# A change to a kernel

A Trainium2 kernel in raw Bass. Each change is traced through the code before it is run; then its result is given, and at the end why.

## The inputs

From the reference program:

~~~python
D_MODEL = 1024
BATCH = 1
SEQ = 256
DEPTH = 2
HEAD_DIM = 64
NA_HEADS = 8
DIFF_HEADS = 4
GQA_Q_HEADS = 8
GQA_KV_HEADS = 2
BRANCH_WIDTH = 512
N_BRANCHES = 3
D_FF = 2816
GRID_W = 64
NA_WIN_ROWS = 8
NA_WIN_COLS = 16
WINDOW = 128
BLOCK = 128
T5_BUCKETS = 32
T5_MAX_DIST = 128
T5_HEADS = DIFF_HEADS + GQA_Q_HEADS
NEG_INF = -1e30
EPS = 1e-6
PROJ_SPLITS = (
    NA_HEADS * HEAD_DIM, NA_HEADS * HEAD_DIM, NA_HEADS * HEAD_DIM,
    DIFF_HEADS * 2 * HEAD_DIM, DIFF_HEADS * 2 * HEAD_DIM, DIFF_HEADS * 2 * HEAD_DIM,
    GQA_Q_HEADS * HEAD_DIM, GQA_KV_HEADS * HEAD_DIM, GQA_KV_HEADS * HEAD_DIM,
)
W_IN_COLS = sum(PROJ_SPLITS)
PROJ_OFFSETS = tuple(sum(PROJ_SPLITS[:i + 1]) for i in range(len(PROJ_SPLITS) - 1))
CHUNK = 64
N_MEM = 256
N_A_LAYERS = DEPTH // 2
N_B_LAYERS = DEPTH - N_A_LAYERS
MAIN_WIDTH = 3 * D_MODEL // 4
MEM_WIDTH = D_MODEL // 4
MIX_WIDTH = MAIN_WIDTH + MEM_WIDTH
HG_HEAD_DIM = 128
HG_HEADS = MAIN_WIDTH // HG_HEAD_DIM
MEM_HEADS = 4
def setup_inputs(seed=0):
    out = dict(first_inputs(seed))
    for name, value in second_inputs(seed + 1).items():
        if name != "x":
            out[name + "_2"] = value
    return out
def setup_inputs(seed=0):
    import zlib
    import numpy as np
    out = dict(_drawn_inputs(seed))
    spreads = {}
    factors = {'b_gate': 8.0,
     'na_rpb': 3.627,
     'diff_subln_g': 3.693,
     'gqa_sink': 8.0,
     'ffn1_norm_2': 4.724,
     'mix_norm_2': 3.891,
     'mem_norm_2': 8.0,
     'mem_q_gain_2': 8.0,
     'mem_k_gain_2': 8.0,
     'hgrn_o_gain_2': 5.566,
     'fox_q_gain_2': 25.037,
     'kv_norm_2': 8.0,
     'fox_f_bias_2': 5.952,
     'fox_k_gain_2': 21.96,
     'ffn2_norm_2': 5.561}
    for name, (base, spread) in spreads.items():
        noise = np.random.default_rng([zlib.crc32(name.encode()), seed]).standard_normal(out[name].shape)
        drawn = base * np.exp(spread * noise) if base else spread * noise
        out[name] = __import__('jax').numpy.asarray(drawn.astype(out[name].dtype))
    for name, factor in factors.items():
        out[name] = (out[name] * factor).astype(out[name].dtype)
    return out
~~~

## The kernel

This version passes the check below. Parts that the changes do not touch are left out, as marked.

~~~python
import math
from contextlib import ExitStack
import numpy as np
import concourse.bass as bass
from concourse import mybir
F32 = mybir.dt.float32
F32R = mybir.dt.float32r
ALU = mybir.AluOpType
ACT = mybir.ActivationFunctionType
AX_X = mybir.AxisListType.X
P = 128
D_MODEL = 1024
SEQ = 256
DEPTH = 2
D_FF = 2816
KT = D_MODEL // P
FT = D_FF // P
TT = SEQ // P
HD = 64
# ... lines 20 to 22 left out
GRID_W = 64
RING = 4
SLOT = 16 * P
# ... lines 26 to 30 left out
R_BG, R_LB, R_HG, R_SUB, R_MQ, R_MK, R_FQ, R_FK, R_FB, R_BOTH, R_EPS = 0, 48, 54, 55, 57, 59, 61, 62, 63, 64, 72
# ... lines 32 to 50 left out
    first = np.clip(col - 8, 0, GRID_W - 16)
# ... lines 52 to 76 left out
        self.fill = [0] * 8
        self.o = 0
        self.link = 0
# ... lines 80 to 91 left out
def mixed_transformer(nc, A, C, out):
# ... lines 93 to 131 left out
    HEADS = 6
# ... lines 133 to 137 left out
        before = [("sums", j - 1, 0)] if j else []
# ... lines 139 to 168 left out
    with ExitStack() as ctx:
        def sb(name, shape, dt=F32):
            return ctx.enter_context(nc.sbuf_tensor(name, shape, dt))
        def sem(name):
            return ctx.enter_context(nc.semaphore(name))
        ring_base = (nc.sbuf_base + 31) // 32 * 32
        sb("weights", [P, RING * SLOT + 8])
        raw = nc.alloc_sbuf_tensor_at("raw", [P, RING, SLOT], F32, offset=ring_base)
        wlo = nc.alloc_sbuf_tensor_at("wlo", [P, RING, SLOT], F32R, offset=ring_base)
        whi = sb("whi", [P, RING, SLOT], F32R)
        xT = sb("xT", [P, KT, SEQ])
# ... lines 180 to 182 left out
        tick = sb("tick", [P, 2])
        accT = sb("accT", [P, 2, 2, SEQ])
# ... lines 185 to 188 left out
        memk = sb("memk", [P, DEPTH, 2, SEQ])
# ... lines 190 to 213 left out
        K = 1024
# ... lines 215 to 255 left out
        hS = at("hS", 54 * K + 256, [P, TT, P])
        hdiag = at("hdiag", 75 * K + 512, [P, TT, HD])
        hcross = at("hcross", 55 * K + 256, [P, P])
# ... lines 259 to 276 left out
        ps = ctx.enter_context(nc.psum_tensor("ps", [P, 8, 512], F32))
# ... lines 278 to 283 stand in the diff
        acc_copied = sem("acc_copied")
        summed = sem("summed")
        acc_free = sem("acc_free")
        z_post = sem("z_post")
        gate_done = sem("gate_done")
        x_ready = sem("x_ready")
# ... lines 290 to 296 left out
        filled = [sem(f"filled{i}") for i in range(8)]
        drained = [sem(f"drained{i}") for i in range(8)]
# ... lines 299 to 302 left out
        hx_ready, hs_ready = sem("hx_ready"), sem("hs_ready")
        ho_sq, ho_lo, ho_rs, ho_n = sem("ho_sq"), sem("ho_lo"), sem("ho_rs"), sem("ho_n")
        hl_hi, seg_ready = sem("hl_hi"), sem("seg_ready")
        hs_half, hn_rs, hn_mul, hg_mul = sem("hs_half"), sem("hn_rs"), sem("hn_mul"), sem("hg_mul")
# ... lines 307 to 316 left out
        mk_sq, mk_rs = sem("mk_sq"), sem("mk_rs")
        small_exp = sem("small_exp")
# ... lines 319 to 324 stand in the diff
        vecs = [(0, R_NORM, 0, A["norm_g"].rearrange("l j (k p) -> (l j k) p", p=P)),
# ... lines 326 to 367 left out
        def _(sp):
            n = Place()
            def load(g, r, src):
# ... lines 371 to 377 stand in the diff
                if kind not in SLOTS:
                    continue
                if kind == "ffn":
# ... lines 381 to 384 left out
                    ring_loop(sp, FT // 2, pair)
# ... lines 386 to 388 left out
                else:
                    for s in range(SLOTS[kind]):
                        load(n.g + s, (n.g + s) % RING, slot_sources(kind, arg[0] if arg else 0, s))
                        if kind == "start" and s == 2:
                            sp.dma_start(natl[:, 1], A["x"][0].rearrange("(t p) d -> p t d", p=P)).then_inc(nat_in[1], 16)
                            sp.dma_start(cst[:, C_BLK:C_SEG], C[:, C_BLK:C_SEG]).then_inc(cst_in, 16)
                        if kind == "start" and s == 3:
                            sp.dma_start(hot[:, :], C[:, C_HOT:C_END]).then_inc(hot_in, 16)
                n.g += SLOTS[kind]
            sp.wait_ge(blk_ready, 1)
            for k in range(4):
                for q in range(4):
                    dst = bass.AP(out.tensor, k * P + 32 * q, [[D_MODEL, 32], [32 * D_MODEL, SEQ // 32], [1, 32]])
                    sp.dma_start(dst, oblk[32 * q:32 * q + 32, k, :].rearrange("p (c j) -> p c j", j=32)).then_inc(out_sem, 16)
            rows_of = out[0].rearrange("(t p) d -> p t d", p=P)
            for pair in range(2):
                part_ = slice(SEQ * pair, SEQ * pair + SEQ)
                for t, done in ((1, o_high), (0, o_low)):
                    sp.wait_ge(done, pair + 1)
                    sp.dma_start(rows_of[:, t, 512 + SEQ * pair:512 + SEQ * pair + SEQ], onat[:, t, part_]).then_inc(out_sem, 16)
            sp.wait_ge(out_sem, 16 * (16 + 2 * TT))
        @block.gpsimd
        def _(pool):
# ... lines 412 to 436 left out
            for kind, *arg in PLAN:
                if kind == "mix":
                    l = arg[0]
                    for u, (what, j, _) in enumerate(MIX_UNITS):
                        for c in range(1 if what == "diff" else 2):
# ... lines 442 to 457 left out
                            else:
                                head = j - 4 if what == "diff" else 4 + 2 * (j - 8) + c
# ... lines 460 to 477 left out
        def _(pe):
# ... lines 479 to 612 left out
            for kind, *arg in PLAN:
                if kind == "start":
# ... lines 615 to 660 left out
                    def later_vectors():
                        pe.wait_ge(x_ready, 4)
# ... lines 663 to 679 left out
                elif kind == "ffn":
# ... lines 681 to 695 left out
                        for m in range(2):
                            slot(n.g + 2 + 2 * i + m, n.g + 2 + 2 * j + m, n.e + 2 + 2 * i + m, n.e + m, h)
# ... lines 698 to 711 stand in the diff
                        return ps[:, 2 * ((n.e + nt // 2) % 2) + nt % 2 if nt < 4 else nt, :]
                    for s in range(FT // 2):
                        weights(n.g + s)
                        r = (n.g + s) % RING
                        if s == 0:
                            for m in range(2):
                                pe.wait_ge(summed, n.e - 1 + m)
                                for k in range(4):
# ... lines 720 to 722 left out
                                    last = product([down(nt) for nt in nts], r, [k * 512 + nt * P for nt in nts], act[:, k, :],
                                                   k == 0, False)
                        elif s == 5:
                            pe.wait_ge(act_lo, FT // 2 * (n.f + 1))
                            for nt in range(0, KT, 2):
# ... lines 728 to 736 stand in the diff
                                                   nt >= 4 and kk == 0, nt < 4 and kk == 1)
                                if nt < 4:
                                    last.then_inc(down_done, 1)
# ... lines 740 to 746 stand in the diff
                                                   act[:, 16 + kk, :], False, kk == 3)
                                if nt == 0:
                                    last.then_inc(down_done, 1)
                        else:
                            for kk in range(4):
                                k = 4 * (s % 6) + kk if s < 5 else 4 * (s - 6) + kk
                                if s < 5 and k % 2 == 0:
# ... lines 754 to 762 stand in the diff
                                    gate_totals()
                        last.then_inc(slot_done, 1)
# ... lines 765 to 767 left out
                elif kind == "mix":
                    e0 = n.e
                    turned_fill = {}
                    def logits(b):
                        pe.wait_ge(acc_free, e0 + {"na": 4, "diff": 10, "gqa": 15}[BATCHES[b][0][0]])
                        for i in range(2):
                            u = 2 * b + i
                            keys = kdup[:, (u - 8) // 2, :] if u >= 8 else qk[:, u, 1, :]
                            for c in range(2):
                                rows_ = slice(HD * c, HD * c + HD)
# ... lines 778 to 1151 left out
        def _(act_e):
# ... lines 1153 to 1160 left out
            def split(g, gr):
                if isinstance(g, int) and g >= TOTAL:
                    return
                act_e.wait_ge(raw_in[gr % RING], 4 * g + (16 - 4 * (gr % RING)))
                if not isinstance(g, int) or g >= RING:
                    act_e.wait_ge(slot_done, g - (RING - 1))
                fn(whi[:, gr % RING, :], raw[:, gr % RING, :], ACT.Copy).then_inc(hi_done, 1)
# ... lines 1168 to 1204 left out
            def token_out(g, bank, dst, scales):
# ... lines 1206 to 1208 left out
                last.then_inc(acc_copied, 1)
            def rsqrt(dst, srcs, width, drains, done):
                load_roots()
                for b, (d, src) in zip(drains, srcs):
                    act_e.wait_ge(filled[b], n.fill[b])
                    fn(d, src, ACT.Ln, bias=epsc[:, 0:1], scale=1.0 / width).then_inc(drained[b], 1)
# ... lines 1215 to 1230 left out
            def rows_out(dst, src, b=6, scale=1.0):
                n.use(b)
                act_e.wait_ge(filled[b], n.fill[b])
                fn(dst, src, ACT.Copy, scale=scale).then_inc(drained[b], 1)
# ... lines 1235 to 1240 left out
            for kind, *arg in PLAN:
                if kind == "start":
# ... lines 1243 to 1247 left out
                    def mem_pair(l, j):
# ... lines 1249 to 1251 left out
                        for i in range(2):
                            k = 2 * j + i
# ... lines 1254 to 1274 stand in the diff
                    copy_out(0, 0, 0, 0)
                    token_sums(0, range(1, 2))
                    token_sums(1)
                    load_roots()
                    fn(ssq[:, :], ssq[:, :], ACT.Ln, bias=epsc[:, 0:1], scale=1.0 / D_MODEL).then_inc(ssq_done, 1)
# ... lines 1280 to 1284 left out
                    guard[0] = (acc_free, 1)
# ... lines 1286 to 1289 left out
                    guard[0] = (acc_free, 3)
# ... lines 1291 to 1298 left out
                    act_e.wait_ge(acc_free, 3)
                    fn(qm[:, 1], memk[:, 1], ACT.Square).then_inc(mk_sq, 1)
# ... lines 1301 to 1308 left out
                elif kind == "norm":
                    act_e.wait_ge(slot_done, n.g)
# ... lines 1311 to 1513 left out
                elif kind == "hgrn":
                    def head(what, hh, t):
                        if what == "turn":
                            n.use(2)
                            act_e.wait_ge(filled[2], n.fill[2])
                            fn(hlh[:, hh % 2].rearrange("p a n -> p (a n)"), ps[:, 2, 0:SEQ], ACT.Copy).then_inc(hl_hi, 1)
                        elif what == "decay":
                            if table[0] == "sigmoid":
                                load_roots()
                            for b in range(2):
                                n.use(4 + b)
                                act_e.wait_ge(filled[4 + b], n.fill[4 + b])
                                if t == b == 0:
                                    act_e.wait_ge(lf_done, hh // 2 + 1)
                                    fn(hX[:, hh % 2, 0, :], hlf[:, hh // 2 % 2, hh % 2, :], ACT.Exp)
                                l0 = 4 if t else 1
                                fn(hX[:, hh % 2, l0:4 * t + 4, b * P:(b + 1) * P],
                                   ps[:, 4 + b, 0:(4 * t + 4 - l0) * P].rearrange("p (a n) -> p a n", n=P),
                                   ACT.Exp).then_inc(drained[4 + b], 1)
# ... lines 1533 to 1540 stand in the diff
                            act_e.wait_ge(filled[b], n.fill[b])
                            root = hroot if hh // 2 == 1 else sq[:, 6:8, :]
                            if hh == 4:
                                act_e.wait_ge(hn_mul, 1)
                            fn(sq[:, hh, :], ps[:, b, P:3 * P], ACT.Copy)
                            fn(root[:, hh % 2, :], ps[:, b, P:3 * P], ACT.Square).then_inc(drained[b], 1)
                        else:
                            root = hroot if hh == 1 else sq[:, 6:8, :]
                            flat = root[:, :, :].rearrange("p a n -> p (a n)")
                            b = norm_bank(hh)
                            n.use(b)
                            rsqrt(flat, [(flat, ps[:, b, :])], P, [b], hn_rs)
                    def mem(what, u):
# ... lines 1554 to 1566 left out
                        elif what == "values":
                            act_e.wait_ge(filled[MEM_VALUES], n.use(MEM_VALUES))
                            fn(yh[:, 6:8, 0:SEQ], ps[:, MEM_VALUES, :].rearrange("p (a n) -> p a n", a=2), ACT.Copy).then_inc(y_hi, 1)
                    def turn_at(s, p):
                        for what, z in hgrn_order(s)[p]:
                            if what != "head":
# ... lines 1573 to 1579 stand in the diff
                    for s in range(13):
                        if s < 2:
                            split(n.g + s + 2, n.g + s + 2)
                        if s == 0:
# ... lines 1584 to 1589 stand in the diff
                        def logs():
                            act_e.wait_ge(f_gate, hp + 1)
                            fn(hlf[:, hp % 2], hlf[:, hp % 2], ACT.Ln).then_inc(lf_done, 1)
# ... lines 1593 to 1600 stand in the diff
                            fn(dst, t, ACT.Sigmoid if part == 0 else ACT.Tanh).then_inc(z_post, 1)
                            table[0] = "sigmoid" if part == 0 else "tanh"
# ... lines 1603 to 1741 left out
        def _(dve):
            n = Place()
            v = nc.vector
            def link(ins):
                n.link += 1
                ins.then_inc(dve_link, 1)
                dve.wait_ge(dve_link, n.link)
            def split(g, gr):
                if isinstance(g, int) and g >= TOTAL:
                    return
                dve.wait_ge(hi_done, g + 1)
                v.tensor_tensor(wlo[:, gr % RING, :], raw[:, gr % RING, :], whi[:, gr % RING, :].bitcast(F32), ALU.subtract)\
                    .then_inc(lo_done, 1)
            def acc(er):
                return ps[:, 2 * (er % 2):2 * (er % 2) + 2, 0:SEQ]
            def add_up(dst, c, e, er, cr=None, scaled=True, root=None):
                dve.wait_ge(acc_copied, c + 1)
                v.tensor_tensor(dst, acc(er), accT[:, (c if cr is None else cr) % 2], ALU.add).then_inc(summed, 1)
                dve.wait_ge(summed, e + 1)
                if not scaled:
                    return
                if root is None:
                    dve.wait_ge(rstd_ready, n.n)
                v.tensor_tensor(dst, dst, rstd2 if root is None else root, ALU.mult).then_inc(acc_free, 1)
            def token_taken(c, e):
                dve.wait_ge(acc_copied, c + 1)
                dve.wait_ge(summed, e)
                v.memset(tick[:, 0:1], 0.0).then_inc(summed, 1)
                dve.wait_ge(acc_free, e)
                v.memset(tick[:, 1:2], 0.0).then_inc(acc_free, 1)
# ... lines 1772 to 1778 left out
            def sum_squares(j, weighted=False):
                n.squares += 1
                dve.wait_ge(sq_ready, n.squares)
                if weighted:
                    for i in range(2):
                        k = 2 * j + i
                        if j == 0:
                            ins = v.tensor_scalar(sqw[:, i, :], sq[:, k, :], gain(1, R_BOTH + k), None, ALU.mult)
                        else:
                            ins = v.scalar_tensor_tensor(sqw[:, i, :], sq[:, k, :], gain(1, R_BOTH + k), sqw[:, i, :], ALU.mult, ALU.add)
# ... lines 1789 to 1804 left out
            def small_vectors():
# ... lines 1806 to 1831 left out
                for l in range(DEPTH):
                    lam_init = 0.8 - 0.6 * math.exp(-0.3 * l)
                    link(v.tensor_tensor(lamw[:, l, 4:5], lamw[:, l, 3:4], lamw[:, l, 2:3], ALU.subtract))
                    link(v.tensor_scalar(lamw[:, l, 4:5], lamw[:, l, 4:5], -lam_init, None, ALU.add))
            for kind, *arg in PLAN:
                if kind == "start":
# ... lines 1838 to 1845 left out
                    def take(j):
                        dve.wait_ge(nat_turned, 4 + j + 1)
                        v.tensor_copy(xT[:, 2 * j:2 * j + 2, :].rearrange("p a n -> p (a n)"), ps[:, 4 + j, :]).then_inc(x_ready, 1)
                    dve.wait_ge(gm_turned, 1)
                    v.tensor_copy(gmem[:, :], ps[:, 3, 0:16]).then_inc(gm_in, 1)
# ... lines 1851 to 1860 stand in the diff
                        mem_pair(0, j)
                    quarter(0, 0)
                    mem_pair(0, 3)
                    for q in range(1, 4):
                        quarter(0, q)
                    for q in range(4):
                        quarter(1, q)
# ... lines 1868 to 1870 left out
                    dve.wait_ge(acc_copied, 1)
                    v.tensor_tensor(memk[:, 0], acc(0), accT[:, 0], ALU.add).then_inc(summed, 1)
# ... lines 1873 to 1877 left out
                    for i in range(4):
# ... lines 1879 to 1884 stand in the diff
                    v.tensor_copy(rstd[:, 0:SEQ], ps[:, 3, SEQ:]).then_inc(rstd_ready, 1)
                    n.n = 1
                    dve.wait_ge(rstd_ready, 1)
                    rstdm2 = bass.AP(rstdm[:, :].tensor, rstdm[:, :].offset, [rstdm[:, :].ap[0], [0, 2], [1, SEQ]])
# ... lines 1889 to 1902 stand in the diff
                    n.use(5)
                    dve.wait_ge(filled[5], 1)
                    v.scalar_tensor_tensor(t5s[0:12, :], ps[0:12, 5, :], 1.0 / SCALE, hot[0:12, 512:1024],
                                           ALU.mult, ALU.add).then_inc(t5_done, 1)
# ... lines 1907 to 1909 left out
                    token_taken(3, 3)
# ... lines 1911 to 1923 left out
                elif kind == "ffn":
# ... lines 1925 to 1928 left out
                    def pair(i, j):
                        g, gr = n.g + 2 * i, n.g + 2 * j
                        add_up(b1, n.c + 2 * i + 1, n.e + 2 * i + 1, n.e + 1, n.c + 1)
                        dve.wait_ge(acc_free, n.e + 2 * i + 2)
# ... lines 1933 to 1947 left out
                    if arg[0] == 6:
                        dve.wait_ge(fz_log, 3)
                        v.tensor_tensor_scan(fz[:, 0, :], fz[:, 2, :], fz[:, 1, :], 0.0, ALU.add, ALU.subtract).then_inc(fl_ready, 1)
# ... lines 1951 to 1954 left out
                    def gate_rows(heads):
                        for hh in heads:
                            ins = v.scalar_tensor_tensor(fb[:, 0, hh, :], fb[:, 1, hh, :], fdn[:, 1, hh:hh + 1], caus[:, 0, :],
# ... lines 1958 to 1966 left out
                    for s in range(FT // 2):
# ... lines 1968 to 1986 left out
                        if arg[0] == 4 and 1 <= s <= 4:
                            dve.wait_ge(final_rstd, 1)
                            for k in (2 * s - 2, 2 * s - 1):
                                ins = v.scalar_tensor_tensor(xT[:, k, :], xT[:, k, :], gain(0, R_FINAL + k), rstdf[:, :],
                                                             ALU.mult, ALU.mult)
                            ins.then_inc(x_ready, 1)
                            n.x += 1
# ... lines 1994 to 2005 stand in the diff
                                else:
                                    dve.wait_ge(slot_done, n.g + s + 1)
                                b = 2 * ((n.e + j) % 2) if j < 2 else 2 * j
                                x2 = xT[:, 2 * j:2 * j + 2, :]
                                t = accT[:, j % 2]
                                link(v.scalar_tensor_tensor(t, ps[:, b:b + 2, SEQ:], 0.5, x2, ALU.mult, ALU.add))
                                v.scalar_tensor_tensor(x2, ps[:, b:b + 2, 0:SEQ], 0.5, t, ALU.mult, ALU.add).then_inc(x_ready, 1)
                            if arg[0] == 7 and s == 5:
                                dve.wait_ge(x_ready, n.x + 2)
                                v.transpose(oblk[:, :, :].rearrange("p k n -> p (k n)"), xT[:, 0:4, :].rearrange("p k n -> p (k n)")).then_inc(blk_ready, 1)
# ... lines 2016 to 2023 left out
                elif kind == "mix":
                    l = arg[0]
                    turned_last = {}
                    def reduce(b):
                        for i in range(2):
                            kind, j, _ = BATCHES[b][i]
                            for c in range(2):
# ... lines 2031 to 2046 left out
                                for a in range(TT):
                                    ins = v.tensor_tensor_reduce(Lmix[:, i, c, a, :], ps[:, bank, a * SEQ:(a + 1) * SEQ], toeplitz(r, a),
                                                                 -SCALE, 3e38, ALU.add, ALU.min, m[:, a:a + 1])
                                ins.then_inc(drained[bank], 1)
                                if kind == "gqa":
                                    head = 2 * (j - 8) + c
# ... lines 2053 to 2056 left out
                    def scale(b):
                        for i in range(2):
# ... lines 2059 to 2067 left out
                            for c in range(1 if kind == "diff" else 2):
                                for a in range(TT):
                                    ins = v.tensor_scalar(Lmix[:, i, c, a, :], Lmix[:, i, c, a, :], r[:, c, a:a + 1], None, ALU.mult)
                            if kind == "diff":
                                link(ins)
                                for a in range(TT):
                                    ins = v.scalar_tensor_tensor(Lmix[:, i, 0, a, :], Lmix[:, i, 1, a, :], r[:, 1, a:a + 1],
# ... lines 2075 to 2176 left out
                elif kind == "out":
# ... lines 2178 to 2223 left out
                    if arg[0] == 3:
                        dve.wait_ge(summed, n.e + 4)
                        v.memset(ssum[:, 0, 0, :], 0.0).then_inc(acc_free, 11)
# ... lines 2227 to 2229 left out
                elif kind == "hgrn":
                    def head(what, hh, t):
# ... lines 2232 to 2237 left out
                        elif what == "decay":
# ... lines 2239 to 2244 left out
                            for lv in range(4 * t, 4 * t + 4):
                                w = 1 << lv
                                if lv == 0:
                                    v.tensor_tensor(hX[:, hh % 2, 0, :], hX[:, hh % 2, 0, :], hq[:, hh, :], ALU.mult)
                                    continue
                                d = hX[:, hh % 2, lv, :].rearrange("p (b s j) -> p b s j", s=2, j=w)
                                kq = bass.AP(flat.tensor, flat.offset, [flat.ap[0], [2 * w, P // w], [6 * SEQ + w, 2], [1, w]])
                                ins = v.tensor_tensor(d, d, kq, ALU.mult)
                            ins.then_inc(hx_ready, 1)
                        elif what == "scores":
# ... lines 2255 to 2258 left out
                            v.tensor_copy(hS[0:HD, a:a + m, HD:], ps[0:HD, 6 + a:6 + a + m, 7 * HD:])
# ... lines 2260 to 2262 left out
                            ins = v.tensor_reduce(hdiag[:, a:a + m, :], hmul[:, a:a + m, :].rearrange("p t (l n) -> p t n l", l=7), AX_X, ALU.add)
                            if m == TT:
                                ins.then_inc(drained[top], 1)
                                dve.wait_ge(drained[top], n.fill[top])
# ... lines 2267 to 2279 stand in the diff
                            n.use(sums_bank(hh))
                        else:
                            n.use(norm_bank(hh))
                    def normed(p):
                        dve.wait_ge(hn_rs, p + 1)
                        root = hroot if p == 1 else sq[:, 6:8, :]
                        pair = sq[:, 2 * p:2 * p + 2, :]
                        v.scalar_tensor_tensor(pair, pair, gain(1, R_HG), root[:, :, :], ALU.mult, ALU.mult).then_inc(hn_mul, 1)
                    def mem(what, u):
# ... lines 2289 to 2299 left out
                        elif what == "scale":
# ... lines 2301 to 2304 left out
                            for c in range(2):
                                for a in range(TT):
                                    ins = v.tensor_scalar(Lh[:, u, c, a, :], Lh[:, u, c, a, :], r[:, c, a:a + 1], None, ALU.mult)
                            ins.then_inc(p_ready, 1)
# ... lines 2309 to 2319 left out
                    def turn_at(s, p):
                        for what, z in hgrn_order(s)[p]:
                            if what != "head":
                                mem(what, z)
                            else:
                                for w in head_work(z):
                                    head(*w)
                    def y_gates(p):
                        dve.wait_ge(z_post, n.post0 + 7 + p)
                        gate = hg[:, 2 * p:2 * p + 2, :]
                        link(v.scalar_tensor_tensor(gate, gate, 1.0, accT[:, p % 2], ALU.add, ALU.mult))
                    def y_gated(p):
                        pair = sq[:, 2 * p:2 * p + 2, :]
                        dve.wait_ge(hn_mul, p + 1)
                        v.tensor_tensor(pair, pair, hg[:, 2 * p:2 * p + 2, :], ALU.mult).then_inc(hg_mul, 1)
                    def y_lower(p):
# ... lines 2336 to 2338 left out
                        v.tensor_tensor(yb[:, :, SEQ:], sq[:, 2 * p:2 * p + 2, :], yb[:, :, 0:SEQ].bitcast(F32), ALU.subtract)\
# ... lines 2340 to 2346 stand in the diff
                            v.memset(hS[HD:, :, 0:HD], 0.0)
                            split(n.g + 2, n.g + 2)
                        for p in range(3):
                            if s > 2:
                                split_at(s, p)
                            turn_at(s, p)
# ... lines 2353 to 2362 stand in the diff
                        src = ps[:, 2 * s:2 * s + 2, 0:SEQ] if s < 2 else ps[:, s % 2, :].rearrange("p (a n) -> p a n", a=2)
                        if s == 11:
                            turn_at(s, 3)
                        dve.wait_ge(slot_done, n.g + s + 1)
# ... lines 2367 to 2369 left out
                        if s and part == 1:
# ... lines 2371 to 2373 left out
                            last.then_inc(summed, 1)
                        elif part >= 2 and s:
                            v.scalar_tensor_tensor(dst, src, 0.5, rstd2, ALU.mult, ALU.mult).then_inc(summed, 1)
                        else:
                            v.tensor_tensor(dst, src, rstd2, ALU.mult).then_inc(summed, 1)
# ... lines 2379 to 2384 left out
                        if part == 2 and s:
                            dve.wait_ge(z_post, n.post)
                            q_ = hq[:, 2 * hp:2 * hp + 2, :]
                            link(v.scalar_tensor_tensor(q_, q_, 1.0, t, ALU.add, ALU.mult))
# ... lines 2389 to 2392 left out
                        if s and part == 0:
                            dve.wait_ge(z_post, n.post)
                            for i in range(2):
                                hh = 2 * hp + i
                                link(v.tensor_scalar(t[:, i, :], t[:, i, :], lbc[:, 3, hh:hh + 1], lbc[:, 2, hh:hh + 1],
                                                     ALU.mult, ALU.add))
                            v.tensor_scalar(hk[:, 2 * hp:2 * hp + 2, :], t, -1.0, 1.0, ALU.mult, ALU.add)
                            v.tensor_scalar(hlf[:, hp % 2], t, 1e-18, None, ALU.max).then_inc(f_gate, 1)
                        if s == 1:
                            qk_norm(hqm[:, :, :], gain(1, R_MQ))
# ... lines 2403 to 2409 stand in the diff
                            split_at(s, 3)
                    normed(2)
                    y_gated(2)
                    v.memset(ssum[:, 0, 0, :], 0.0).then_inc(acc_free, 13)
# ... lines 2414 to 2418 left out
                elif kind == "kv":
                    for s in range(7):
# ... lines 2421 to 2424 left out
                        if s < 3:
                            add_up(fk[:, 2 * s:2 * s + 2, :], c, e, e)
                        elif s < 6:
                            token_taken(c, e)
                        else:
                            dve.wait_ge(acc_copied, c + 1)
                            v.tensor_tensor(fz[:, 0, :], ps[:, 2 * (e % 2) + 1, 0:SEQ], accT[:, c % 2, 1, :], ALU.add).then_inc(summed, 1)
                            dve.wait_ge(summed, e + 1)
                            v.tensor_tensor(fz[:, 0, :], fz[:, 0, :], rstd[:, 0:SEQ], ALU.mult).then_inc(acc_free, 1)
                            dve.wait_ge(acc_free, e + 1)
                            v.tensor_scalar(fz[:, 0, :], fz[:, 0, :], gain(1, R_FB), None, ALU.add).then_inc(fz_ready, 1)
# ... lines 2436 to 2442 left out
                elif kind == "fox":
                    p0 = n.post
                    turned_fill = {}
                    def logits(u):
# ... lines 2447 to 2449 left out
                        for c in range(2):
# ... lines 2451 to 2461 left out
                            for a in range(TT):
                                m = P if a else SEQ
                                ins = v.tensor_tensor_reduce(Lf[:, u % 2, c, a, 0:m], ps[:, b, a * SEQ:a * SEQ + m],
# ... lines 2465 to 2467 left out
                    def scaled(u):
# ... lines 2469 to 2478 left out
                        for c in range(2):
                            for a in range(TT):
                                m = P if a and FOX_UNITS[u][0] == "fox" else SEQ
                                pt = Lf[:, u % 2, c, a, 0:m]
                                ins = v.tensor_scalar(pt, pt, r[:, c, a:a + 1], None, ALU.mult)
# ... lines 2484 to 2568 left out
~~~

## The check

Each version is built for the chip and then run in the instruction-level simulator with its race detector on. The run must end, and the outputs must be finite and agree with the reference within bounds. A version can fail by a data race, a semaphore race, a deadlock, NaN or inf, wrong values, a read of memory that it has not written, or a refusal by the build. The simulator fills memory that was never written with NaN and refuses most reads of bytes that still belong to an earlier tile. The race detector takes semaphore waits and drains, with what follows from them, as order. Queue order serves between TensorE's matmuls and transposes, except in the row-tile case below; on another engine it does not order a compute instruction's write after an earlier compute instruction's read, whatever the distance. It also counts as data races, when nothing orders them, two engines on one PSUM bank and 32-partition quadrant, reads included; two matmuls from different row tiles of one tiling mode into one bank and quadrant; and two Pool instructions in which different Q7 cores both read or both write the same 16 partitions, the cores being counted from each operand's start partition. A wait on an engine's compute instruction covers its earlier compute instructions. Most reads of SBUF or PSUM bytes last written under another tensor's name are refused, padding included.

## Change 1, to the kernel above

~~~diff
--- before.py
+++ after.py
@@ -278,6 +278,7 @@
         ident, blk, pre, one = (cst[:, c:c + P] for c in (C_ID, C_BLK, C_PRE, C_ONE))
         gain = lambda tile, row: cols[:, tile, row:row + 1]
         raw_in = [sem(f"raw_in{i}") for i in range(RING)]
+        raw_part = [sem(f"raw_part{i}") for i in range(6)]
         hi_done, lo_done = sem("hi_done"), sem("lo_done")
         hi_part, lo_part = sem("hi_part"), sem("lo_part")
         slot_done = sem("slot_done")
@@ -319,6 +320,7 @@
         nat_turned, t5_done = sem("nat_turned"), sem("t5_done")
         lb_ready, fz_ready, fz_log, fl_ready = sem("lb_ready"), sem("fz_ready"), sem("fz_log"), sem("fl_ready")
         gate_out, gate_in = sem("gate_out"), sem("gate_in")
+        cross_out = sem("cross_out")
         blk_ready, o_low, o_high, out_sem = sem("blk_ready"), sem("o_low"), sem("o_high"), sem("out_sem")
         dve_link = sem("dve_link")
         block = ctx.enter_context(nc.Block())
@@ -371,7 +373,11 @@
                 if not isinstance(g, int) or g >= RING:
                     sp.wait_ge(slot_done, g - (RING - 1))
                 dst = raw[:, r, :].rearrange("p (k n) -> p k n", k=src.shape[1])
-                sp.dma_start(dst, src).then_inc(raw_in[r], 16)
+                if isinstance(g, int) and g < 2:
+                    for q in range(4):
+                        sp.dma_start(dst[:, 2 * q:2 * q + 2], src[:, 2 * q:2 * q + 2]).then_inc(raw_in[g] if q == 3 else raw_part[3 * g + q], 16)
+                else:
+                    sp.dma_start(dst, src).then_inc(raw_in[r], 16)
             sp.dma_start(cst[:, C_ID:C_ID + P], C[:, C_ID:C_ID + P]).then_inc(id_in, 16)
             sp.dma_start(natl[:, 0], A["mem_2"][0].rearrange("(t p) d -> p t d", p=P)).then_inc(nat_in[0], 16)
             for kind, *arg in PLAN:
@@ -698,14 +704,15 @@
                     ring_loop(pe, FT // 2 - 1, pair)
                     n.g += FT
                     n.e += FT
-                    def last_rows(kks, width, first, last):
+                    def last_rows():
+                        pe.wait_ge(cross_out, 1)
                         for nt in (6, 7):
-                            for kk, k in kks:
-                                w = slice(kk * width + (nt if width == D_MODEL else nt - 4) * P, kk * width + (nt if width == D_MODEL else nt - 4) * P + P)
-                                mm(ps[:, nt, 0:SEQ], whi[:, r, w], act[:, k, 0:SEQ], start=first and kk == 0, stop=False, skip_group_check=True)
-                                mm(ps[:, nt, 0:SEQ], whi[:, r, w], act[:, k, SEQ:], start=False, stop=False, skip_group_check=True)
-                                ins = mm(ps[:, nt, 0:SEQ], wlo[:, r, w], act[:, k, 0:SEQ], start=False, stop=last and kk == 3, skip_group_check=True)
-                            if last and nt == 6:
+                            for kk in range(4):
+                                w = slice(kk * 512 + (nt - 4) * P, kk * 512 + (nt - 3) * P)
+                                mm(ps[:, nt, 0:SEQ], whi[:, r, w], act[:, 16 + kk, 0:SEQ], start=False, stop=False, skip_group_check=True)
+                                mm(ps[:, nt, 0:SEQ], whi[:, r, w], act[:, 16 + kk, SEQ:], start=False, stop=False, skip_group_check=True)
+                                ins = mm(ps[:, nt, 0:SEQ], wlo[:, r, w], act[:, 16 + kk, 0:SEQ], start=False, stop=kk == 3, skip_group_check=True)
+                            if nt == 6:
                                 ins.then_inc(down_done, 1)
                         return ins
                     def down(nt):
@@ -728,9 +735,6 @@
                                 for b in range(4, 8):
                                     if nt == 4 and n.fill[b]:
                                         pe.wait_ge(drained[b], n.fill[b])
-                                if arg[0] == 7 and nt == 6:
-                                    last = last_rows([(kk, 20 + kk) for kk in range(2)], D_MODEL, True, False)
-                                    continue
                                 for kk in range(2):
                                     last = product([down(nt), down(nt + 1)], r,
                                                    [kk * D_MODEL + nt * P, kk * D_MODEL + (nt + 1) * P], act[:, 20 + kk, :],
@@ -740,7 +744,7 @@
                         elif s == 10:
                             for nt in (0, 2):
                                 if arg[0] == 7 and nt == 2:
-                                    last = last_rows([(kk, 16 + kk) for kk in range(4)], 512, False, True)
+                                    last = last_rows()
                                     continue
                                 for kk in range(4):
                                     last = product([down(4 + nt), down(5 + nt)], r, [kk * 512 + nt * P, kk * 512 + (nt + 1) * P],
@@ -754,9 +758,6 @@
                                     pe.wait_ge(act_lo, FT // 2 * n.f + k // 2 + 1)
                                 b0 = 0 if s < 5 else 4
                                 for nt in (0, 2):
-                                    if arg[0] == 7 and s > 5 and nt == 2:
-                                        last = last_rows([(kk, k)], 512, False, False)
-                                        continue
                                     last = product([down(b0 + nt), down(b0 + nt + 1)], r,
                                                    [kk * 512 + nt * P, kk * 512 + (nt + 1) * P], act[:, k, :], False, False)
                                 if arg[0] == 6 and (s, kk) == (1, 1):
@@ -1254,21 +1255,22 @@
                             last = fn(hm[:, l, k, 0:SEQ], ps[:, 4 + j, i * SEQ:(i + 1) * SEQ], ACT.Copy,
                                       scale=gmem[:, KT * l + k:KT * l + k + 1])
                         last.then_inc(h_hi, 1)
-                    def first_quarter(q):
+                    def quarter(g, q):
                         part_ = slice(512 * q, 512 * q + 512)
-                        act_e.wait_ge(raw_in[0], 16)
-                        fn(whi[:, 0, part_], raw[:, 0, part_], ACT.Copy).then_inc(hi_done if q == 3 else hi_part, 1)
+                        act_e.wait_ge(raw_in[g] if q == 3 else raw_part[3 * g + q], 16)
+                        fn(whi[:, g, part_], raw[:, g, part_], ACT.Copy).then_inc(hi_done if q == 3 else hi_part, 1)
                     token_sums(0, range(1))
                     act_e.wait_ge(gm_in, 1)
                     mem_pair(0, 0)
                     mem_pair(0, 1)
-                    first_quarter(0)
+                    quarter(0, 0)
                     mem_pair(0, 2)
-                    first_quarter(1)
+                    quarter(0, 1)
                     mem_pair(0, 3)
-                    first_quarter(2)
-                    first_quarter(3)
-                    split(1, 1)
+                    quarter(0, 2)
+                    quarter(0, 3)
+                    for q in range(4):
+                        quarter(1, q)
                     for j in range(4):
                         mem_pair(1, j)
                     split(2, 2)
@@ -1533,8 +1535,18 @@
                         elif what == "scores":
                             for t_ in t:
                                 n.use(6 + t_)
+                            if hh == HEADS - 1:
+                                a = t[0]
+                                act_e.wait_ge(hs_half, a + 1)
+                                fn(hS[HD:, a, HD:], hdiag[HD:, a, :], ACT.Copy)
+                                last = fn(hS[0:HD, a, 0:HD], hdiag[0:HD, a, :], ACT.Copy)
+                                if a:
+                                    last.then_inc(hs_ready, 1)
                         elif what == "cross":
                             n.use(2)
+                            if hh == HEADS - 1:
+                                act_e.wait_ge(filled[2], n.fill[2])
+                                fn(hcross[:, :], ps[:, 2, SEQ:SEQ + P], ACT.Copy).then_inc(drained[2], 1)
                         elif what == "sums":
                             b = sums_bank(hh)
                             n.use(b)
@@ -1573,7 +1585,8 @@
                                 mem(what, z)
                             else:
                                 for w in head_work(z):
-                                    head(*w)
+                                    if w != ("sums", HEADS - 1, 0):
+                                        head(*w)
                     def y_upper(p):
                         act_e.wait_ge(hg_mul, p + 1)
                         fn(yh[:, 2 * p:2 * p + 2, 0:SEQ], sq[:, 2 * p:2 * p + 2, :], ACT.Copy).then_inc(y_hi, 1)
@@ -1584,6 +1597,8 @@
                             mean_log()
                             mean_root()
                         for p in range(3):
+                            if (s, p) == (12, 1):
+                                split(n.g + 15, n.g + 15)
                             turn_at(s, p)
                         hp, part = ((s - 1) // 3, (s - 1) % 3) if s < 10 else (s - 10, 3)
                         t = accT[:, 1 if part == 2 else s % 2 if part == 3 else 0]
@@ -1593,8 +1608,8 @@
                         if s in (5, 6, 8, 9, 11):
                             turn_at(s, 3)
                         if s == 12:
-                            split(n.g + 15, n.g + 15)
                             y_upper(1)
+                            head("sums", HEADS - 1, 0)
                         if s and part != 1:
                             act_e.wait_ge(summed, n.e + s + 1)
                             dst = t if part == 0 else (hg if part == 3 else hq)[:, 2 * hp:2 * hp + 2, :]
@@ -1851,10 +1866,10 @@
                     dve.wait_ge(gm_in, 1)
                     def quarter(g, q):
                         part_ = slice(512 * q, 512 * q + 512)
-                        if g or q == 3:
+                        if q == 3:
                             dve.wait_ge(hi_done, g + 1)
                         else:
-                            dve.wait_ge(hi_part, q + 1)
+                            dve.wait_ge(hi_part, 3 * g + q + 1)
                         v.tensor_tensor(wlo[:, g, part_], raw[:, g, part_], whi[:, g, part_].bitcast(F32), ALU.subtract)\
                             .then_inc(lo_done if q == 3 else lo_part, 1)
                     for j in range(3):
@@ -1879,6 +1894,9 @@
                         last = v.tensor_scalar(diag[:, i, :], ident, ssq[:, i:i + 1], None, ALU.mult)
                     last.then_inc(diag_ready, 1)
                     split(3, 3)
+                    dve.wait_ge(acc_copied, 2)
+                    dve.wait_ge(summed, 1)
+                    v.memset(tick[:, 0:1], 0.0).then_inc(summed, 1)
                     n.use(3)
                     dve.wait_ge(filled[3], 1)
                     v.tensor_copy(rstdm[:, :], ps[:, 3, 0:SEQ])
@@ -1889,14 +1907,16 @@
                     v.memset(ssum[:, 0, 0, :], 0.0).then_inc(drained[3], 1)
                     dve.wait_ge(summed, 1)
                     v.tensor_tensor(memk[:, 0], memk[:, 0], rstdm2, ALU.mult).then_inc(acc_free, 1)
-                    token_taken(1, 1)
+                    dve.wait_ge(acc_free, 1)
+                    v.memset(tick[:, 1:2], 0.0).then_inc(acc_free, 1)
                     dve.wait_ge(cols_in, 1)
                     n.h = 2
                     for j in range(4):
                         norm_pair(j, R_NORM)
                     n.h = 3
-                    add_up(memk[:, 1], 2, 2, 2, root=rstdm2)
+                    add_up(memk[:, 1], 2, 2, 2, scaled=False)
                     split(4, 4)
+                    v.tensor_tensor(memk[:, 1], memk[:, 1], rstdm2, ALU.mult).then_inc(acc_free, 1)
                     n.use(6)
                     dve.wait_ge(filled[6], 1)
                     v.tensor_copy(cols[:, 1, :], ps[:, 6, 0:P]).then_inc(drained[6], 1)
@@ -1994,12 +2014,16 @@
                         if s in (5, 10):
                             dve.wait_ge(x_ready, n.x + 2 * (s // 5) - 2)
                             pair = (s // 5 * 2 - 2, s // 5 * 2 - 1)
+                            if arg[0] == 7 and s == 10:
+                                dve.wait_ge(slot_done, n.g + s)
+                                v.scalar_tensor_tensor(accT[:, 1], ps[:, 6:8, SEQ:], 0.5, xT[:, 6:8, :], ALU.mult, ALU.add).then_inc(cross_out, 1)
+                                dve.wait_ge(cross_out, 1)
                             for j in pair:
                                 if arg[0] == 7 and j == 3:
                                     dve.wait_ge(down_done, 3 * (n.f - 1) + 4)
-                                    v.scalar_tensor_tensor(xT[:, 6, :], ps[:, 6, 0:SEQ], 0.5, xT[:, 6, :], ALU.mult, ALU.add).then_inc(x_ready, 1)
+                                    v.scalar_tensor_tensor(xT[:, 6, :], ps[:, 6, 0:SEQ], 0.5, accT[:, 1, 0, :], ALU.mult, ALU.add).then_inc(x_ready, 1)
                                     dve.wait_ge(slot_done, n.g + s + 1)
-                                    v.scalar_tensor_tensor(xT[:, 7, :], ps[:, 7, 0:SEQ], 0.5, xT[:, 7, :], ALU.mult, ALU.add).then_inc(x_ready, 1)
+                                    v.scalar_tensor_tensor(xT[:, 7, :], ps[:, 7, 0:SEQ], 0.5, accT[:, 1, 1, :], ALU.mult, ALU.add).then_inc(x_ready, 1)
                                     continue
                                 if j < 3:
                                     dve.wait_ge(down_done, 3 * (n.f - 1) + j + 1)
@@ -2267,13 +2291,15 @@
                             else:
                                 n.half += 1
                                 ins.then_inc(hs_half, 1)
-                                dve.wait_ge(hs_half, n.half)
+                                return
                             v.tensor_copy(hS[HD:, a:a + m, HD:], hdiag[HD:, a:a + m, :])
                             last = v.tensor_copy(hS[0:HD, a:a + m, 0:HD], hdiag[0:HD, a:a + m, :])
                             if top == 7:
                                 last.then_inc(hs_ready, 1)
                         elif what == "cross":
                             n.use(2)
+                            if hh == HEADS - 1:
+                                return
                             dve.wait_ge(filled[2], n.fill[2])
                             v.tensor_copy(hcross[:, :], ps[:, 2, SEQ:SEQ + P]).then_inc(drained[2], 1)
                         elif what == "sums":
@@ -2340,7 +2366,7 @@
                             .then_inc(y_lo, 1)
                     n.post0, n.half = n.post, 0
                     def split_at(s, p):
-                        if p == (3 if s < 6 or s == 12 else 0 if s % 3 == 0 else 2) and s > 1:
+                        if p == (3 if s < 6 or s == 12 else 0 if s % 3 == 0 else 2) and 1 < s != 11:
                             split(n.g + s + 2, n.g + s + 2)
                     for s in range(13):
                         if s == 0:
@@ -2353,10 +2379,10 @@
                             if (s, p) == (11, 0):
                                 y_gates(0)
                                 y_gated(0)
-                            if (s, p) == (12, 0):
-                                y_gated(1)
                             if (s, p) == (12, 1):
                                 y_lower(0)
+                                y_gates(1)
+                                y_gated(1)
                         hp, part = ((s - 1) // 3, (s - 1) % 3) if s < 10 else (s - 10, 3)
                         t = accT[:, 1 if part == 2 else s % 2 if part == 3 else 0]
                         dst = hqm[:, :, :] if s == 0 else t
@@ -2403,7 +2429,7 @@
                         if s in (8, 11):
                             normed((s - 8) // 3)
                         if s == 11:
-                            y_gates(1)
+                            split(n.g + 13, n.g + 13)
                         if s == 12:
                             y_gates(2)
                         if 2 < s < 6:
~~~

### Trace

1. Hunks in order.
- Adds semaphores `raw_part[0..5]` and `cross_out`.
- SP loads slots 0 and 1 in four quarters each. The last quarter increments `raw_in[g]`, the others `raw_part[3g+q]`.
- PE `last_rows` becomes slot-10 only, waits `cross_out`, and touches banks 6 and 7. The special cases at s=5 and s>5 go.
- ACT start: `quarter(g, q)` for both slots.
- ACT hgrn: head 5's hS halves and hcross copied here, its sums moved to right after `y_upper(1)` at s=12, and split n.g+15 moved to (12,1).
- DVE start: `hi_part` counts change, the `summed` tick of c=1 comes earlier, and the memk[:,1] multiply comes after `split(4, 4)`.
- DVE last ffn: accT[:,1] takes the cross half of banks 6 and 7.
- DVE hgrn: the head-5 copies are gone, split n.g+13 comes later, and y_gates(1)/y_gated(1) move to (12,1).

2. Quarter loads. Each quarter is `dst[:, 2q:2q+2]`. With k=8 and n=256 that is 512 columns, the same as `part_ = slice(512*q, ...)`. Could a quarter be read before it lands? ACT waits `raw_in[g] if q == 3 else raw_part[3*g+q]` at 16, and each semaphore belongs to one DMA, so no wait mixes two transfers. The Trainium skill's DMA page asks for exactly one semaphore per transfer in flight. For later rounds, `split` asks raw_in[0] for 4*4+16 = 32 at g=4. That slot has 16 from its last quarter and 16 from the next load, so the count holds.

3. `hi_part`: ACT issues g=0 q=0,1,2 as 1,2,3 and g=1 as 4,5,6. DVE waits `3*g+q+1`, which gives 1..6. `hi_done` is 1 then 2 at q=3, matching `g + 1`. The DVE writes wlo over raw only after ACT's read of that quarter, so no hazard is left. Reloading raw[0] for g=4 waits slot_done 1, which lies behind the PE's use of all quarters.

4. Start, `summed`. After memk[:,0] gives summed 1, DVE now waits acc_copied 2 and summed 1, and the tick gives 2. Can acc_copied 2 depend on something DVE does later? It comes from ACT's copy of e=1. Ahead of it in ACT's printed stream are the ssq log and lines that are left out, and `guard[0] = (acc_free, 1)` is set after those. PE's e=1 needs lo_done 2, which DVE gave earlier, and `diag_ready` precedes the new wait. No cycle is visible.

5. Does summed 2 free bank 3 too early? DVE still has to read `ps[:, 3, 0:SEQ]` and `ps[:, 3, SEQ:]`. The next odd product is e=3, a token slot (`token_taken(3, 3)`). Values of 256 tokens by 256 columns are 512 fp32 per partition, one bank, and `token_out` takes a single bank argument. Bank 3 already held the gain rows and the rstd row around e=1, which suggests tokens sit in bank 2. The PE lines that choose it are left out, so a small doubt stays. `acc_free` still runs 1 then 2, with the wait between them.

6. memk[:,1]. `add_up(..., scaled=False)` waits summed 3 and returns. `split(4, 4)` waits hi_done 5, then the multiply gives acc_free 3. The read-after-write is closed by the summed wait. Cycle test: ACT has `act_e.wait_ge(acc_free, 3)` before the Square. If ACT's split of slot 4 stood after that wait, hi_done 5 and acc_free 3 would wait on each other. Those ACT lines (1286 to 1298, 1301 to 1308) are left out. slot_done 1 is available early, so an earlier position is possible, and nothing printed shows a cycle.

7. Last ffn, PE. At s=5, banks 6 and 7 now take `product` with start at kk=0, as banks 4 and 5 do. The main sum goes to 0:SEQ and the cross terms to SEQ:. Slots 6 to 9 do the same. At s=10, `last_rows` puts all three products for k=16..19 into 0:SEQ with start False. These columns have their written bits set, so they accumulate. k coverage: 20, 21, then 0..15, with 16..19 last, so no k is missing or doubled. The total is 0:SEQ plus the cross half as of slot 9.

8. Last ffn, DVE. At s=10 it waits `slot_done, n.g + s`, so slot 9 is complete. It then reads `ps[:, 6:8, SEQ:]` while the PE may be in nt=0, which writes banks 4 and 5: different banks. PE enters banks 6 and 7 only after `pe.wait_ge(cross_out, 1)`, so the collision rule is met. Could the two waits lock each other? Slot 9's increment precedes slot 10 in PE's stream, so they cannot. The operands are one PSUM and one SBUF tensor, legal on VectorE.

9. accT[:,1] there: its last user is j=1 at s=5, whose second instruction increments x_ready. The wait `n.x + 2*(10//5) - 2 = n.x + 2` covers that. j=2 uses accT[:,0]. j=3 waits down_done 4 (nt=6), then slot_done n.g+11, and adds accT[:,1,0] and accT[:,1,1]. xT[:,6:8] is overwritten after `dve.wait_ge(cross_out, 1)`, which closes the write after read. Values: 0.5*cross + x + 0.5*main, correct.

10. hgrn scores, head 5. DVE writes hS[0:HD, a, HD:] from PSUM, reduces into hdiag[:, a], increments hs_half and returns. ACT waits `a + 1` (1, then 2), copies both halves, and a=1 increments hs_ready. PE waiting on hs_ready is behind ACT, which is behind DVE's hs_half 2, so the DVE-written part is covered too. Could ACT's increment satisfy a wait meant for head 4? DVE's head-4 increment precedes its hs_half, so the order holds. Whether any other head uses m=1 is in the left-out plan lines; ACT's `a = t[0]` fits head 5 alone.

11. The removed `dve.wait_ge(hs_half, ...)` had ordered DVE's hmul read. a=1 uses other hmul and hdiag slices. Whether a later buffer shares their bytes is in left-out `at` lines, and that exposure remains.

12. hcross: ACT waits filled[2], and the PE product behind it follows head 4's sums in program order, so the old hcross has been read. `drained[2]` still gets one increment, and DVE keeps `n.use(2)`.

13. Moved sums: `w != ("sums", 5, 0)` skips it, and ACT's s=12 runs it after `y_upper(1)`, which needs hg_mul 2. DVE gives that at (12,1) from y_gates(1) and y_gated(1), whose needs are z_post n.post0+8 (s=11) and hn_mul 2 (normed(1) at s=11). Neither needs head 5's sums. y_gates(1) reads accT[:,1]. s=12 writes accT[:,0], so the delay does not lose it. normed(2) is after the loop, consistent with a later norm.

14. Splits: ACT's n.g+15 waits slot_done n.g+12, the end of s=11, which does not need ACT's (12,1). DVE n.g+13 and n.g+14 stay in order (end of s=11, then `split_at(12, 3)`), before the next kind uses them. At s=11 the excluded call is replaced exactly once.

15. Weighing: no printed line gives a fault. The riskiest new access is DVE's read of banks 6 and 7 in the middle of the accumulation, closed by slot_done n.g+10 before it and PE's `cross_out` wait after it. What remains is a deadlock around acc_free 3 or a race from the dropped hs_half wait, both in unseen lines. The forecast is that the version passes.

Verdict before the run: it passes the check (chance of passing: 77 in 100).

### Result

The version passed the check.

## Why change 1 passed

A near version failed with a data race:

~~~text
PsumBankConflict: PSUM bank conflict (core 0): DVE READ(ps) and the earlier PE WRITE(ps) both use PSUM bank 6, partitions 0-31, and nothing orders them: the earlier instruction is PE instruction #13675 and engine DVE is only synchronized with PE instructions through #13656.
Prior Instruction I-11992 :  PE Matmult out=[dt.float32@ps_set+3072:[[4096, 128], [1, 256]]] in=[dt.float32r@act_69_set+8192:[[11264, 128], [1, 256]], dt.float32r@wlo_50_set+256:[[8192, 128], [1, 128]]] start_tensor_calc=False stop_tensor_calc=False tile_size=(128, 128) tile_position=(0, 0) 
[cut]
~~~

From that version to this one:

~~~diff
--- before.py
+++ after.py
@@ -321,4 +321,5 @@
         lb_ready, fz_ready, fz_log, fl_ready = sem("lb_ready"), sem("fz_ready"), sem("fz_log"), sem("fl_ready")
         gate_out, gate_in = sem("gate_out"), sem("gate_in")
+        cross_out = sem("cross_out")
         blk_ready, o_low, o_high, out_sem = sem("blk_ready"), sem("o_low"), sem("o_high"), sem("out_sem")
         dve_link = sem("dve_link")
@@ -705,4 +706,5 @@
                     n.e += FT
                     def last_rows():
+                        pe.wait_ge(cross_out, 1)
                         for nt in (6, 7):
                             for kk in range(4):
@@ -2015,5 +2017,6 @@
                             if arg[0] == 7 and s == 10:
                                 dve.wait_ge(slot_done, n.g + s)
-                                link(v.scalar_tensor_tensor(accT[:, 1], ps[:, 6:8, SEQ:], 0.5, xT[:, 6:8, :], ALU.mult, ALU.add))
+                                v.scalar_tensor_tensor(accT[:, 1], ps[:, 6:8, SEQ:], 0.5, xT[:, 6:8, :], ALU.mult, ALU.add).then_inc(cross_out, 1)
+                                dve.wait_ge(cross_out, 1)
                             for j in pair:
                                 if arg[0] == 7 and j == 3:
~~~

The riskiest access is the VectorE instruction at s=10 that reads `ps[:, 6:8, SEQ:]` in the middle of the last feed-forward accumulation. `dve.wait_ge(slot_done, n.g + s)` covers PE only through slot 9. In slot 10, PE first writes banks 4 and 5, then `last_rows` writes columns 0:SEQ of banks 6 and 7. Disjoint columns do not help: by the PSUM page, two engines must not use one bank and quadrant together.

What keeps it right is `.then_inc(cross_out, 1)` on that read and `pe.wait_ge(cross_out, 1)` at the head of `last_rows`.

The near version had the same read in `link(...)`, so only VectorE waited for it. Its message names a DVE read and PE #13675 on bank 6, with DVE synchronized through #13656. The PE output starts at 3072 = 6 * 512, with wlo offset 256 = (6 - 4) * P and act offset 8192 = 16 * 512: the first `wlo` matmul of `last_rows`, nt=6, kk=0. The read is likely the `accT[:, 1]` instruction, which the message does not name. No cycle arises, since slot 9's increment precedes PE's wait.

The trace in hindsight. The forecast was right. Step 8 decided it: slot_done n.g+10 before the read and `cross_out` after it, with banks 4 and 5 in between. Step 9 closes the reuse of accT[:,1] and the overwrite of xT[:,6:8].

The pass settles, for the simulator, the doubts left in step 5 (bank 3), step 6 (the order of ACT's slot-4 split and its `acc_free` 3 wait) and step 11 (bytes shared with hmul). Those rested on left-out lines, as did step 10's claim that head 5 alone uses single halves and step 12's order of the old hcross reads. Behaviour on a chip was not run.

To carry over. When another engine reads part of a PSUM bank in the middle of an accumulation whose matmuls have `skip_group_check=True`, as here, check order in both directions: a wait that covers the earlier matmuls before the read, and a PE wait that covers the read before the next matmul into that bank and quadrant, even for other columns.
